# Four attention layers, a modulated pooling-attention block and product-key experts

A Trainium2 kernel in raw Bass, and a series of changes to it. Each change is traced through the code, then its result is given.

Weights arrive by DMA in chunks of two pieces; ACT copies each piece into `w_hi`, DVE writes the remainder into `w_lo`, and PE multiplies both, with `piece_hi`, `piece_lo` and `piece_used` counting the pieces. PE fills pairs of PSUM banks that ACT and DVE empty, counted in `evac_act` and `evac_dve`. In the expert layer ACT applies Gelu to the first table's products and writes them to `hidden`. DVE's `one_hot` then builds `hot1` and `hot2` for four tokens at a time in two slots, PE's `gates` multiplies them into bank 4 or 5, and `gate_hidden` multiplies the result into `hidden`. This runs as 64 steps for each half of the keys, ordered by `hot_ready`, `g_full` and `g_taken`, while the splits stay a few pieces ahead of PE.

## The inputs

The reference program's inputs, by name, type and shape:

~~~text
x: float32 [1, 256, 1024]
ln_g: float32 [4, 1024]
ln_b: float32 [4, 1024]
mla_w_in: float32 [2, 1024, 1696]
mla_q_norm: float32 [2, 384]
mla_w_q_up: float32 [2, 384, 1536]
mla_kv_norm: float32 [2, 256]
mla_w_kv_up: float32 [2, 256, 2048]
mla_w_out: float32 [2, 1024, 1024]
swa_w_in: float32 [1, 1024, 2560]
swa_sinks: float32 [1, 16]
swa_w_out: float32 [1, 1024, 1024]
fox_w_in: float32 [1, 1024, 4112]
fox_b_f: float32 [1, 16]
fox_w_out: float32 [1, 1024, 1024]
c_2: float32 [1, 1024]
w_ada_2: float32 [1, 1024, 6144]
b_ada_2: float32 [1, 6144]
norm_mix_g_2: float32 [1, 1024]
w_in_2: float32 [1, 1024, 4096]
pool_w_2: float32 [1, 4, 128, 128]
pool_scale_2: float32 [1, 512]
w_branch_pool_2: float32 [1, 512, 1024]
w_branch_attn_2: float32 [1, 512, 1024]
w_out_2: float32 [1, 1024, 1024]
norm_ffn_g_2: float32 [1, 1024]
peer_wq_2: float32 [1, 1024, 2048]
peer_sub_keys_2: float32 [1, 8, 2, 128, 128]
peer_u_2: float32 [1, 16384, 1024]
peer_v_2: float32 [1, 16384, 1024]
norm_final_g_2: float32 [1024]
~~~

## The kernel

This version passes the check below. Parts that the changes do not touch are left out, as marked.

~~~python
import concourse.bass as bass
import numpy as np
from concourse import mybir
from contextlib import ExitStack
F32 = mybir.dt.float32
F32R = mybir.dt.float32r
U32 = mybir.dt.uint32
ALU = mybir.AluOpType
ACT = mybir.ActivationFunctionType
AX = mybir.AxisListType
P = 128
S = 256
B = S // P
D = 1024
KD = D // P
DEPTH = 4
ALPHA = float((2 * DEPTH) ** 0.25)
LN_EPS = 1e-5
RMS_EPS = 1e-6
NEG = -1e30
HEADS = 16
HD = 64
Q_RANK, KV_RANK, ROPE = 384, 256, 32
MLA_DK = HD + ROPE
MLA_IN = Q_RANK + KV_RANK + ROPE + D
LATENT = Q_RANK + KV_RANK
MLA_GATE = LATENT + ROPE
SWA_KV = 4
SWA_GROUP = HEADS // SWA_KV
WINDOW = 128
MOBA_HEADS = 8
AW = MOBA_HEADS * HD
ROT = HD // 4
POOL_WINDOWS = (2, 4, 8, 16)
PG = len(POOL_WINDOWS)
PEER_HEADS = 8
GT = 4
NKEYS = 128
TOPK = 16
HK = PEER_HEADS * TOPK
COLS = 512
CK = 4
CHUNK = CK * COLS
PIECE = CHUNK // 2
PACE = 15
PK = CK // 2
RAW = 2
RING = 4
PAIRS = 2
ARENA = NKEYS * S
X_TOK = 22528
REST = X_TOK + B * D
KEPT = [("ident", P), ("iota", NKEYS), ("zeros", P)]
TABLES = KEPT + [("causal", 384), ("band", 384), ("dist", 384), ("tri", P), ("ones", P),
                 ("mcos", 32), ("msin", 32), ("bcos", 16), ("bsin", 16), ("headrow", HEADS)]
KEPT_W = sum(n for _, n in KEPT)
TABLE_W = sum(n for _, n in TABLES)
# ... lines 58 to 94 left out
class Unit:
    def __init__(self, plan, kind, dst, how, ktiles=KD, cols=COLS, pieces=0, k0=0, col0=0, tiles=4, width=P, pair=None):
        self.kind, self.dst, self.how = kind, dst, how
        self.ktiles, self.cols, self.pieces, self.k0, self.col0 = ktiles, cols, pieces, k0, col0
# ... lines 99 to 116 left out
def build(nc, x_in, stream, table_in, bands_in, ln_in, mla_norm_in, sinks_in, wf_in, bf_in, c_in, bada_in, g2_in,
          pool_w_in, pool_scale_in, aug_in, keys_in, x_spill, gate_spill, out):
    n_chunks = stream.shape[0]
    with ExitStack() as ctx:
        def sb(name, shape, dt=F32):
            return ctx.enter_context(nc.sbuf_tensor(name, shape, dt))
        def sem(name):
            return ctx.enter_context(nc.semaphore(name))
# ... lines 125 to 151 left out
        banks = ctx.enter_context(nc.psum_tensor("banks", [P, 8, COLS], F32))
        def const(name):
            names = [n for n, _ in TABLES]
            a = sum(n for _, n in TABLES[:names.index(name)])
            n = dict(TABLES)[name]
            if a < KEPT_W:
                return kept[:, a:a + n]
            return arena[:, REST + a - KEPT_W:REST + a - KEPT_W + n]
# ... lines 160 to 167 left out
        def bank_of(unit, part):
            return banks[:, 2 * unit.pair + part, :]
# ... lines 170 to 208 left out
        def split_turn_units(tiles, t_at=0):
            return turn_units(None, tiles, how=SPLIT2, t_at=t_at)
        def token_units(dst, width, how=COPY2, pieces=4, **k):
            return [Unit(plan, "token", [dst[:, b, c:min(c + COLS, width)] for b in range(B)], how,
                         cols=min(COLS, width - c), pieces=pieces, **k) for c in range(0, width, COLS)]
# ... lines 214 to 219 left out
        for l in range(DEPTH):
            kind = ("mla", "swa", "fox")[l % 3]
            L = dict(kind=kind, l=l)
# ... lines 223 to 231 left out
            elif kind == "swa":
                L["q"] = feature_units(attn["qT"], KD)
                L["kv"] = [Unit(plan, "mixed", [attn["kT"][:, 0:2], attn["v"][:, :, 0:256]], COPY2, pieces=4)]
                L["gate"] = token_units(attn["gate"], D, SILU2)
                L["oT"] = split_turn_units(KD)
            else:
                L["f"] = [Unit(plan, "own", [forget[:, :, :]], [("dve", "add_bias")])]
                L["q"] = feature_units(attn["qT"], KD)
# ... lines 240 to 242 left out
                L["cum"] = [Unit(plan, "own", [cum[:, :, :]], [("dve", "copy")])]
                L["cumT"] = [Unit(plan, "own", [None], [("dve", "cumT")])]
                L["oT"] = split_turn_units(KD)
            L["out"] = residual_units()
            layers.append(L)
        M = dict(kind="moba", l=DEPTH)
        M["ada"] = [Unit(plan, "own", [moba["mod"][:, s, c * COLS:(c + 1) * COLS]], [("dve", "add")], pieces=4)
                    for s in range(6) for c in range(2)]
        M["hT"] = split_turn_units(KD)
# ... lines 252 to 261 left out
        M["pool"] = [Unit(plan, "token", [moba["m"][:, b, c * COLS:(c + 1) * COLS] for b in range(B)], [("dve", "gate_pool")] * 2,
                          ktiles=4, pieces=2, col0=c) for c in range(2)]
        M["attn"] = [Unit(plan, "token", [moba["m"][:, b, c * COLS:(c + 1) * COLS] for b in range(B)], [("dve", "gate_attn")] * 2,
                          ktiles=4, pieces=2, k0=4, col0=c) for c in range(2)]
        M["mT"] = split_turn_units(KD)
        M["out"] = [Unit(plan, "token", [x_tok[:, b, c:c + COLS] for b in range(B)], [("dve", "gate1")] * 2, col0=c, pieces=4)
                    for c in range(0, D, COLS)]
        E = {}
        E["hT"] = split_turn_units(KD)
        E["q"] = feature_units(peer["qT"], 2 * PEER_HEADS)
        E["scores"] = [Unit(plan, "own", [peer["scores"][:, b, 4 * j:4 * j + 4] for b in range(B)], COPY2) for j in range(4)]
        E["pick"] = [Unit(plan, "turn", [hidx[:, 0:2], hidx[:, 2:3]], COPY2, tiles=3, pair=3)]
        x_loaded, tables_loaded, ln_loaded, norm_loaded = sem("x_loaded"), sem("tables_loaded"), sem("ln_loaded"), sem("norm_loaded")
        spilled, keys_loaded, end_loaded = sem("spilled"), sem("keys_loaded"), sem("end_loaded")
        piece_hi, piece_lo, hidden_hi, hidden_lo = sem("piece_hi"), sem("piece_lo"), sem("hidden_hi"), sem("hidden_lo")
        fox_loaded, moba_loaded, g2_loaded, aug_loaded = sem("fox_loaded"), sem("moba_loaded"), sem("g2_loaded"), sem("aug_loaded")
        chunk_landed = [sem(f"chunk_landed{s}") for s in range(RAW)]
        piece_used, unit_full = sem("piece_used"), sem("unit_full")
        evac_act, evac_dve = sem("evac_act"), sem("evac_dve")
        x_ready = sem("x_ready")
        ln_used = sem("ln_used")
        dve_order, act_order = sem("dve_order"), sem("act_order")
        var_ready, dev_ready = sem("var_ready"), sem("dev_ready")
        squares_ready, latent_ready, gate_silu = sem("squares_ready"), sem("latent_ready"), sem("gate_silu")
        q_roped, k_built = sem("q_roped"), sem("k_built")
        scores_full, scores_taken, max_ready = sem("scores_full"), sem("scores_taken"), sem("max_ready")
        probs_ready, probsT_full, probsT_ready = sem("probs_ready"), sem("probsT_full"), sem("probsT_ready")
        out_full, out_taken = sem("out_full"), sem("out_taken")
        f_abs, f_exp, f_log, aug_ready, aug_used = sem("f_abs"), sem("f_exp"), sem("f_log"), sem("aug_ready"), sem("aug_used")
        c_silu, c_rep, h_ready, merged_ready = sem("c_silu"), sem("c_rep"), sem("h_ready"), sem("merged_ready")
        eps_ready = sem("eps_ready")
        shifted_ready, exp_ready, pick_ready = sem("shifted_ready"), sem("exp_ready"), sem("pick_ready")
        a_taken = sem("a_taken")
        wf_split = sem("wf_split")
        hot_ready, g_full, g_taken = sem("hot_ready"), sem("g_full"), sem("g_taken")
        v_full, back_copied, back_full, rms_ready, stored = sem("v_full"), sem("back_copied"), sem("back_full"), sem("rms_ready"), sem("stored")
        pool_dma = sem("pool_dma")
        evac_sem = {"act": evac_act, "dve": evac_dve}
        def wait_full(eng, unit):
            if unit.pieces:
                eng.wait_ge(piece_used, unit.pieces_done)
            else:
                eng.wait_ge(unit_full, unit.fulls)
        def wait_put(eng, units):
            for e in ("act", "dve"):
                counts = [part[e] for u in units for part in u.part_count if e in part]
                if counts:
                    eng.wait_ge(evac_sem[e], max(counts))
        block = ctx.enter_context(nc.Block())
        n_pieces = 2 * n_chunks
        FIRST_U = n_pieces - 2 * NKEYS
        FIRST_V = n_pieces - NKEYS
        HALF = NKEYS // 2
        @block.sync
        def _(sp):
            sp.dma_start(x_tok, x_in.rearrange("(b p) d -> p b d", p=P)).then_inc(x_loaded, 16)
# ... lines 318 to 330 left out
        def _(pool):
# ... lines 332 to 347 left out
            pool.wait_ge(ln_used, DEPTH)
            load(moba["mod"].rearrange("p a n -> p (a n)"), rows(bada_in), moba_loaded)
            load(moba["pw"], pool_w_in, moba_loaded)
            load(moba["ps"], pool_scale_in, moba_loaded)
            load(moba["c"], c_in, moba_loaded)
            load(moba["bands"].rearrange("p a b n -> p (a b n)"), bands_in, moba_loaded)
            load(gain, rows(g2_in[0]), g2_loaded)
            pool.wait_ge(h_ready, 1)
            load(gain, rows(g2_in[1]), g2_loaded)
            pool.wait_ge(merged_ready, 1)
            load(peer["keys"], keys_in, keys_loaded)
            pool.wait_ge(x_ready, DEPTH + 1)
            pool.dma_start(x_spill, x_tok).then_inc(spilled, 16)
# ... lines 361 to 367 left out
        def _(pe):
            piece = [0]
            def bank_free(unit):
                if unit.n >= PAIRS and unit.pair < PAIRS:
                    wait_put(pe, [plan[unit.n - PAIRS]])
# ... lines 373 to 419 left out
            heads_done = [0]
            def attention(heads, q, k, v, fox=False):
                g0 = heads_done[0]
                def scores(h):
                    g = g0 + h
                    if g >= 2:
                        pe.wait_ge(scores_taken, g - 1)
                    bank = banks[:, 4 + g % 2]
                    qh, kh = q(h), k(h)
                    if fox:
                        pe.wait_ge(aug_ready, h + 1)
                    for cols, qb, n in (((0, P), 0, P), ((P, 3 * P), 1, 2 * P)):
                        mm = pe.matmul(bank[:, cols[0]:cols[1]], qh[:, qb * P:(qb + 1) * P], kh[:, 0:n],
                                       start=(qb == 0), stop=not fox, skip_group_check=True)
                        if fox:
                            r = HD * (h % 2)
                            mm = pe.matmul(bank[:, cols[0]:cols[1]], attn["aug"][r:r + 48, h % 2, qb * P:(qb + 1) * P],
                                           aug[r:r + 48, 1, 0:n], start=False, stop=True, skip_group_check=True)
                    mm.then_inc(scores_full, 1)
                def turn_probs(h):
                    g = g0 + h
                    pe.wait_ge(probs_ready, g + 1)
                    if g >= 1:
                        pe.wait_ge(probsT_ready, g)
                    for c in range(3):
                        mm = pe.transpose(banks[:, 6, c * P:(c + 1) * P], probs[:, g % 2, c * P:(c + 1) * P], ident)
                    mm.then_inc(probsT_full, 1)
                def outputs(h):
                    g = g0 + h
                    pe.wait_ge(probsT_ready, g + 1)
                    if g >= 1:
                        pe.wait_ge(out_taken, g)
                    o = banks[:, 7, 0:2 * HD]
                    pt = probsT[:, g % 2]
                    pe.matmul(o[:, 0:HD], pt[:, 0:P], v(h, 0), start=True, stop=True, skip_group_check=True)
                    pe.matmul(o[:, HD:2 * HD], pt[:, P:2 * P], v(h, 0), start=False, stop=False, skip_group_check=True)
                    pe.matmul(o[:, HD:2 * HD], pt[:, 2 * P:3 * P], v(h, 1), start=False, stop=True,
                              skip_group_check=True).then_inc(out_full, 1)
                for i in range(heads + 2):
                    if i < heads:
                        scores(i)
                    if 1 <= i <= heads:
                        turn_probs(i - 1)
                    if i >= 2:
                        outputs(i - 2)
                heads_done[0] += heads
            pe.wait_ge(x_loaded, 16)
            pe.wait_ge(tables_loaded, 32)
            for L in layers:
# ... lines 469 to 493 left out
                elif L["kind"] == "swa":
                    for u in L["q"] + L["kv"] + L["gate"]:
                        project(u)
                    wait_put(pe, L["q"] + L["kv"])
                    def half(h):
                        return HD * (h // SWA_GROUP % 2)
                    attention(HEADS,
                              lambda h: attn["qT"][half(h):half(h) + HD, h // 8 * 4 + h % 4],
                              lambda h: attn["kT"][half(h):half(h) + HD, h // 8],
                              lambda h, b: attn["v"][:, b, HD * (h // SWA_GROUP):HD * (h // SWA_GROUP + 1)])
                    o = attn["o"]
                else:
                    pe.wait_ge(wf_split, 1)
                    unit = L["f"][0]
# ... lines 508 to 519 left out
                    o2 = bank_of(unit, 0)
                    pe.matmul(o2[:, 0:HEADS], const("tri"), forget[:, 0], start=True, stop=True, skip_group_check=True)
                    pe.matmul(o2[:, HEADS:2 * HEADS], const("ones"), forget[:, 0], start=False, stop=False, skip_group_check=True)
                    pe.matmul(o2[:, HEADS:2 * HEADS], const("tri"), forget[:, 1], start=False, stop=True,
                              skip_group_check=True).then_inc(unit_full, 1)
                    wait_put(pe, [unit])
# ... lines 526 to 530 left out
                    wait_put(pe, L["q"] + L["k"] + L["v"])
                    attention(HEADS, lambda h: attn["qT"][HD * (h % 2):HD * (h % 2 + 1), h // 2],
                              lambda h: attn["kT"][HD * (h % 2):HD * (h % 2 + 1), h // 2],
                              lambda h, b: attn["v"][:, b, HD * h:HD * (h + 1)], fox=True)
# ... lines 535 to 538 left out
                wait_put(pe, L["oT"])
                for u in L["out"]:
                    project(u)
            pe.wait_ge(c_rep, 1)
            for u in M["ada"]:
                bank_free(u)
                for k in range(KD):
                    if k % PK == 0:
                        w = take_piece()
                    mm = parts_product(bank_of(u, 0), [c[:, k:k + 1].broadcast_to([P, P]) for c in (c_hi, c_lo)],
                                       [x[:, k % PK] for x in w], k == 0, k == KD - 1)
                    if k % PK == PK - 1:
                        drop_piece(mm)
            pe.wait_ge(h_ready, 1)
            for u in M["hT"]:
                turn(u, moba["h"])
            wait_put(pe, M["hT"])
            for u in M["u"] + M["q"] + M["k"] + M["v"] + M["gates"]:
                project(u)
            unit = M["diffT"][0]
            bank_free(unit)
            wait_put(pe, M["u"])
            for g in range(PG):
                for b in range(B):
                    mm = pe.matmul(bank_of(unit, g // 2)[:, (g % 2) * S:(g % 2 + 1) * S], moba["u"][:, b, g * P:(g + 1) * P],
                                   moba["bands"][:, b, g], start=(g % 2 == 0 and b == 0), stop=(b == B - 1), skip_group_check=True)
            mm.then_inc(unit_full, 1)
            wait_put(pe, [unit])
            unit = M["mixT"][0]
            bank_free(unit)
            for g in range(PG):
                mm = pe.matmul(bank_of(unit, g // 2)[:, (g % 2) * S:(g % 2 + 1) * S], moba["pw"][:, g], moba["diffT"][:, g],
                               start=(g % 2 == 0), stop=True, skip_group_check=True)
            mm.then_inc(unit_full, 1)
            pe.wait_ge(q_roped, 3)
            for u in M["qT"]:
                turn(u, moba["q"])
            pe.wait_ge(k_built, 3)
            for u in M["kT"]:
                turn(u, moba["k"])
            wait_put(pe, M["qT"] + M["kT"] + M["v"])
            attention(MOBA_HEADS, lambda h: moba["qT"][HD * (h % 2):HD * (h % 2 + 1), h // 2],
                      lambda h: moba["kT"][HD * (h % 2):HD * (h % 2 + 1), h // 2],
                      lambda h, b: moba["v"][:, b, HD * h:HD * (h + 1)])
# ... lines 583 to 605 left out
            for j4, u in enumerate(E["scores"]):
                bank_free(u)
                for b in range(B):
                    for j in range(4):
                        mm = pe.matmul(bank_of(u, b)[:, j * P:(j + 1) * P], peer["qT"][:, 4 * j4 + j, b * P:(b + 1) * P],
                                       peer["keys"][:, (4 * j4 + j) * NKEYS:(4 * j4 + j + 1) * NKEYS], start=(j == 0), stop=True,
                                       skip_group_check=True)
                mm.then_inc(unit_full, 1)
            assert piece[0] == FIRST_U and FIRST_U % RING == 0
            def first_table(j, s):
                pe.wait_ge(piece_lo, FIRST_U + j + s + 1)
                pe.wait_ge(a_taken, j + s + 1)
                w = [x[:, s].rearrange("p (k n) -> p k n", n=P) for x in (w_hi, w_lo)]
# ... lines 619 to 621 left out
            def gates(m, s):
                pe.wait_ge(hot_ready, m + s + 1)
                pe.wait_ge(g_taken, m + s + 1)
                for t in range(GT):
                    mm = pe.matmul(banks[:, 4 + s % 2, t * HALF:(t + 1) * HALF], hot2[:, s % 2, t], hot1[:, s % 2, t],
                                   start=(t == 0), stop=True, skip_group_check=True)
                mm.then_inc(g_full, 1)
# ... lines 629 to 645 left out
            with pe.Fori(0, HALF // RING) as i:
                for s in range(RING):
                    first_table(RING * i + HALF, s)
                    gates(RING * i, s)
            pe.wait_ge(a_taken, NKEYS + RING)
            for q in range(4):
                for half in range(2):
                    pe.matmul(banks[:, q, half * 2 * P:(half + 1) * 2 * P], const("zeros"), kept[:, 0:2 * P], start=(half == 0),
                              stop=True, skip_group_check=True)
            with pe.Fori(0, HALF // RING) as i:
                for s in range(RING):
                    second_table(RING * i, s)
                    gates(RING * i + HALF, s)
            with pe.Fori(0, HALF // RING) as i:
                for s in range(RING):
                    second_table(RING * i + HALF, s)
            pe.wait_ge(back_copied, 2)
            for b in range(B):
                for d in range(KD):
                    mm = pe.transpose(banks[:, 4 + 2 * b + d // 4, (d % 4) * P:(d % 4 + 1) * P],
                                      backT[:, d, b * P:(b + 1) * P], ident)
                mm.then_inc(back_full, 1)
        @block.scalar
        def _(act):
            order = [0]
            def link(ins):
                order[0] += 1
                ins.then_inc(act_order, 1)
                act.wait_ge(act_order, order[0])
            done = [0]
            def split_piece(p, s):
                act.wait_ge(chunk_landed[s // 2], 4 * p + 16)
                act.activation(w_hi[:, s], raw[:, s // 2, (s % 2) * PIECE:(s % 2 + 1) * PIECE], ACT.Copy).then_inc(piece_hi, 1)
            def split_ahead(unit):
                while done[0] < unit.pieces_done + RING:
                    if done[0] >= RING:
                        act.wait_ge(piece_used, done[0] - RING + 1)
                    split_piece(done[0] // RING * RING, done[0] % RING)
                    done[0] += 1
            def evacuate(unit):
                split_ahead(unit)
                evacuate_only(unit)
            def evacuate_only(unit):
                for part, (engine, how) in enumerate(unit.how):
                    if engine == "dve":
                        continue
                    wait_full(act, unit)
                    dst = unit.dst[part]
                    if how == "split":
                        dst = xT_hi[:, dst[0]:dst[1]]
                    if how == "pool_scale":
                        for t in range(2):
                            ins = act.activation(xT_hi[:, dst[0] + t], bank_of(unit, part)[:, t * S:(t + 1) * S], ACT.Copy,
                                                 scale=moba["ps"][:, dst[0] + t:dst[0] + t + 1])
                        ins.then_inc(evac_act, 1)
                        continue
                    n = int(np.prod(dst.shape[1:]))
                    src = bank_of(unit, part)[0:dst.shape[0], 0:n]
                    if len(dst.shape) == 3:
                        src = src.rearrange("p (a n) -> p a n", a=dst.shape[1])
                    fn = {"copy": ACT.Copy, "split": ACT.Copy, "silu": ACT.Silu, "sigmoid": ACT.Sigmoid}[how]
                    act.activation(dst, src, fn).then_inc(evac_act, 1)
            heads_done = [0]
            def attention(heads, kind):
                g0 = heads_done[0]
                for i in range(heads + 1):
                    if i < heads:
                        g = g0 + i
                        act.wait_ge(max_ready, g + 1)
                        if g >= 2:
                            act.wait_ge(probsT_full, g - 1)
                        if g >= 4:
                            act.wait_ge(out_taken, g - 3)
                        if kind == "swa":
                            act.activation(sink_exp[:, g % 4], neg_max[:, g % 4], ACT.Exp, bias=sink[:, i:i + 1])
                        for b, (lo, hi) in enumerate(((0, P), (P, 3 * P))):
                            ins = act.activation(probs[:, g % 2, lo:hi], s_sb[:, g % 2, lo:hi], ACT.Exp,
                                                 bias=neg_max[:, g % 4, b:b + 1], accum_out=row_sum[:, g % 4, b:b + 1])
                        ins.then_inc(probs_ready, 1)
                    if i >= 1:
                        g = g0 + i - 1
                        act.wait_ge(probsT_full, g + 1)
                        if g >= 2:
                            act.wait_ge(out_full, g - 1)
                        act.activation(probsT[:, g % 2], banks[:, 6, 0:384], ACT.Copy).then_inc(probsT_ready, 1)
                heads_done[0] += heads
            def deviation(n, scale, eps, src):
                act.wait_ge(var_ready, n)
# ... lines 734 to 736 left out
            for L in layers:
                for u in L["xT"]:
                    evacuate(u)
                if L["kind"] == "mla":
                    for u in L["w_in"]:
                        evacuate(u)
# ... lines 743 to 751 left out
                    for u in L["cT"] + L["q_up"] + L["kv_up"] + L["qT"] + L["kT"]:
                        evacuate(u)
                elif L["kind"] == "swa":
                    act.wait_ge(fox_loaded, 48)
                    for u in L["q"] + L["kv"] + L["gate"]:
                        evacuate(u)
                else:
                    act.wait_ge(f_abs, 1)
                    link(act.activation(forget_t[:, 2], forget_t[:, 1], ACT.Exp, scale=-1.0))
                    act.activation(forget_t[:, 2], forget_t[:, 2], ACT.Ln, bias=1.0).then_inc(f_exp, 1)
                    for u in L["q"] + L["k"] + L["v"] + L["gate"]:
                        evacuate(u)
                attention(HEADS, L["kind"])
                for u in L["oT"] + L["out"]:
                    evacuate(u)
                root += 1
                deviation(root, 1.0, 4, mean_var[:, :, 1])
            act.wait_ge(moba_loaded, 80)
            act.activation(moba["cs"], moba["c"], ACT.Silu).then_inc(c_silu, 1)
            for u in M["ada"]:
                evacuate(u)
            def mean_square(x):
# ... lines 774 to 790 left out
            def gelu(j, s):
                act.wait_ge(piece_used, FIRST_U + j + s + 1)
                split_piece(FIRST_U + j + RING, s)
                act.activation(hidden[:, bass.ds(j + s, 1)].rearrange("p a t -> p (a t)"), banks[:, s, 0:S],
                               ACT.Gelu).then_inc(a_taken, 1)
            def split_hidden(j, s):
                act.activation(xT_hi[:, s], hidden[:, bass.ds(j + s, 1)].rearrange("p a t -> p (a t)"), ACT.Copy).then_inc(hidden_hi, 1)
            def refill(j, s, pieces, rows):
                act.wait_ge(piece_used, FIRST_V + j + s + 1)
                if pieces:
# ... lines 801 to 837 left out
        def _(dve):
            order = [0]
            def link(ins):
                order[0] += 1
                ins.then_inc(dve_order, 1)
                dve.wait_ge(dve_order, order[0])
# ... lines 844 to 849 left out
            def split_rest(s):
                dve.tensor_tensor(w_lo[:, s], raw[:, s // 2, (s % 2) * PIECE:(s % 2 + 1) * PIECE], w_hi[:, s].bitcast(F32),
                                  ALU.subtract).then_inc(piece_lo, 1)
            def split_next():
                dve.wait_ge(piece_hi, done[0] + 1)
                split_rest(done[0] % RING)
                done[0] += 1
# ... lines 857 to 860 left out
            def evacuate_only(unit):
                for part, (engine, how) in enumerate(unit.how):
                    if engine == "act":
                        continue
                    wait_full(dve, unit)
                    dst = unit.dst[part]
                    bank = bank_of(unit, part)
                    if engine == "both":
                        dve.wait_ge(evac_act, unit.part_count[part]["act"])
                        lo, hi = dst
                        if how == "split":
                            ins = dve.tensor_tensor(xT_lo[:, lo:hi], bank[:, 0:(hi - lo) * S].rearrange("p (a n) -> p a n", a=hi - lo),
                                                    xT_hi[:, lo:hi].bitcast(F32), ALU.subtract)
                        else:
                            for t in range(2):
                                ins = dve.scalar_tensor_tensor(out=xT_lo[:, lo + t], in0=bank[:, t * S:(t + 1) * S],
                                                               scalar=moba["ps"][:, lo + t:lo + t + 1],
                                                               in1=xT_hi[:, lo + t].bitcast(F32), op0=ALU.mult, op1=ALU.subtract)
                        ins.then_inc(evac_dve, 1)
                        continue
                    if how == "cumT":
                        dve.wait_ge(aug_loaded, 16)
                        for r in (0, HD):
                            dve.tensor_scalar(aug[r + 32:r + 32 + HEADS, 0], bank[0:HEADS, 0:S], 8.0, None, ALU.mult)
                            ins = dve.tensor_scalar(aug[r:r + HEADS, 1], bank[0:HEADS, 0:S], -8.0, None, ALU.mult)
                        ins.then_inc(evac_dve, 1)
                        continue
                    n = int(np.prod(dst.shape[1:]))
                    src = bank[0:dst.shape[0], 0:n]
                    if len(dst.shape) == 3:
                        src = src.rearrange("p (a n) -> p a n", a=dst.shape[1])
                    if how == "copy":
                        ins = dve.tensor_copy(dst, src)
                    elif how == "residual":
                        ins = dve.scalar_tensor_tensor(out=dst, in0=dst, scalar=ALPHA, in1=src, op0=ALU.mult, op1=ALU.add)
                    elif how == "add_bias":
                        ins = dve.tensor_tensor(dst, src, bf[:, :].unsqueeze(1).broadcast_to([P, B, HEADS]), ALU.add)
                    elif how == "add":
                        ins = dve.tensor_tensor(dst, src, dst, ALU.add)
                    elif how == "gate_pool":
                        c = unit.col0 * COLS
                        ins = dve.tensor_tensor(dst, src, moba["gates"][:, part, c:c + COLS], ALU.mult)
                    elif how == "gate_attn":
                        dve.wait_ge(evac_dve, unit.part_count[part]["dve"] - 1)
                        c = D + unit.col0 * COLS
                        link(dve.tensor_tensor(gated[:, 0], src, moba["gates"][:, part, c:c + COLS], ALU.mult))
                        ins = dve.tensor_tensor(dst, dst, gated[:, 0], ALU.add)
                    elif how == "gate1":
                        dve.wait_ge(evac_dve, unit.part_count[part]["dve"] - 1)
                        link(dve.tensor_tensor(gated[:, 0], src, moba["mod"][:, 2, unit.col0:unit.col0 + COLS], ALU.mult))
                        ins = dve.tensor_tensor(dst, dst, gated[:, 0], ALU.add)
                    ins.then_inc(evac_dve, 1)
            heads_done = [0]
            gated = s_sb[:, :, :].rearrange("p a n -> p (a n)")[:, 0:COLS].unsqueeze(1)
            def attention(heads, kind, scale, o, gate):
                g0 = heads_done[0]
                def scale_mask(h):
                    g = g0 + h
                    bias = const("causal")
                    if kind == "fox":
                        if h >= 2:
                            dve.wait_ge(scores_full, g - 1)
                        r = HD * (h % 2)
                        dve.tensor_scalar(attn["aug"][r:r + 48, h % 2], aug[r:r + 48, 0], const("headrow")[r:r + 48, h:h + 1], None,
                                          ALU.mult).then_inc(aug_ready, 1)
                    if kind == "swa":
                        link(dve.scalar_tensor_tensor(out=attn["bias"][:, h % 2], in0=const("dist"),
                                                      scalar=-float(2.0 ** (-8.0 * (h + 1) / HEADS)), in1=const("band"),
                                                      op0=ALU.mult, op1=ALU.add))
                        bias = attn["bias"][:, h % 2]
                    dve.wait_ge(scores_full, g + 1)
                    if g >= 2:
                        dve.wait_ge(probs_ready, g - 1)
                    ins = dve.scalar_tensor_tensor(out=s_sb[:, g % 2], in0=banks[:, 4 + g % 2, 0:384], scalar=scale, in1=bias,
                                                   op0=ALU.mult, op1=ALU.add)
                    ins.then_inc(scores_taken, 1)
                    dve.wait_ge(scores_taken, g + 1)
                    dve.tensor_reduce(neg_max[:, g % 4, 0:1], s_sb[:, g % 2, 0:P], AX.X, ALU.max, negate=True)
                    b = dve.tensor_reduce(neg_max[:, g % 4, 1:2], s_sb[:, g % 2, P:3 * P], AX.X, ALU.max, negate=True)
                    if kind == "swa":
                        link(b)
                        b = dve.tensor_scalar(neg_max[:, g % 4], neg_max[:, g % 4], neg_sink[:, h:h + 1], None, ALU.min)
                    b.then_inc(max_ready, 1)
                def normalise(h):
                    g = g0 + h
                    dve.wait_ge(probs_ready, g + 1)
                    r = row_sum[:, g % 4]
                    if kind == "swa":
                        link(dve.tensor_tensor(r, r, sink_exp[:, g % 4], ALU.add))
                    link(dve.reciprocal(r, r))
                    dve.wait_ge(out_full, g + 1)
                    for b in range(B):
                        src = banks[:, 7, b * HD:(b + 1) * HD]
                        if gate is None:
                            ins = dve.tensor_scalar(o[:, b, h * HD:(h + 1) * HD], src, r[:, b:b + 1], None, ALU.mult)
                        else:
                            ins = dve.scalar_tensor_tensor(out=o[:, b, h * HD:(h + 1) * HD], in0=src, scalar=r[:, b:b + 1],
                                                           in1=gate[:, b, h * HD:(h + 1) * HD], op0=ALU.mult, op1=ALU.mult)
                    ins.then_inc(out_taken, 1)
                for i in range(heads + 2):
                    if i < heads:
                        scale_mask(i)
                    if i >= 2:
                        normalise(i - 2)
                heads_done[0] += heads
# ... lines 966 to 1088 left out
            dve.tensor_tensor(c_lo[:, :], moba["cs"], c_hi[:, :].bitcast(F32), ALU.subtract).then_inc(c_rep, 1)
            dve.wait_ge(moba_loaded, 80)
            for u in M["ada"]:
                evacuate(u)
            wait_put(dve, M["ada"])
            dve.wait_ge(g2_loaded, 16)
            modulate(moba["h"], gain, moba["mod"][:, 1], moba["mod"][:, 0])
# ... lines 1096 to 1136 left out
            for b in range(B):
                J = 2 * PEER_HEADS
# ... lines 1139 to 1164 left out
                full = [P, PEER_HEADS, TOPK, TOPK]
                link(dve.tensor_tensor(square, halves[:, :, 0].unsqueeze(3).broadcast_to(full),
                                       halves[:, :, 1].unsqueeze(2).broadcast_to(full), ALU.add))
                pace(22)
                for lo in (0, 8):
# ... lines 1170 to 1182 left out
                wide = [P, PEER_HEADS, TOPK]
                dve.tensor_tensor(peer_exp[:, b], cv[:, b], cv[:, b, :, 0:1].broadcast_to(wide), ALU.subtract).then_inc(shifted_ready, 1)
                flat = ci[:, b].rearrange("p h k -> p (h k)")
                note(dve.tensor_scalar(cpart[:, 0], flat, 4, None, ALU.logical_shift_right))
                link(dve.tensor_scalar(cpart[:, 1], flat, 15, None, ALU.bitwise_and))
                link(dve.tensor_copy(cpf, cpart))
                eq = peer["eq"].rearrange("p h (k a) -> p h k a", k=TOPK)
                for side in range(2):
                    at = cpf[:, side].rearrange("p (h k) -> p h k", k=TOPK)
                    link(dve.tensor_tensor(eq, at.unsqueeze(3).broadcast_to(full),
                                           iota16.unsqueeze(1).unsqueeze(1).broadcast_to(full), ALU.is_equal))
                    pace(22)
                    link(dve.tensor_tensor(eq, eq, index_halves[:, :, side].unsqueeze(2).broadcast_to(full), ALU.mult))
                    pace(22)
                    link(dve.tensor_reduce(peer["pick"][:, b, side].rearrange("p (h k) -> p h k", k=TOPK), eq, AX.X, ALU.add))
                    pace(22)
            while done[0] < FIRST_U + RING + HALF:
                split_next()
            for b in range(B):
                wide = [P, PEER_HEADS, TOPK]
                dve.wait_ge(exp_ready, b + 1)
                link(dve.tensor_reduce(small[:, 16 + 8 * b:24 + 8 * b], peer_exp[:, b], AX.X, ALU.add))
                link(dve.reciprocal(small[:, 16 + 8 * b:24 + 8 * b], small[:, 16 + 8 * b:24 + 8 * b]))
                dve.tensor_tensor(peer["pick"][:, b, 2].rearrange("p (h k) -> p h k", k=TOPK), peer_exp[:, b],
                                  small[:, 16 + 8 * b:24 + 8 * b].unsqueeze(2).broadcast_to(wide), ALU.mult).then_inc(pick_ready, 1)
            for u in E["pick"]:
                evacuate_only(u)
            wait_put(dve, E["pick"])
            def one_hot(half, t0, s):
                for t in range(GT):
                    dve.tensor_scalar(hot1[:, s % 2, t], const("iota")[:, half * HALF:(half + 1) * HALF],
                                      hidx[:, 0, bass.ds(t0 + t, 1)], hidx[:, 2, bass.ds(t0 + t, 1)], ALU.is_equal, ALU.mult)
                for t in range(GT):
                    ins = dve.tensor_scalar(hot2[:, s % 2, t], const("iota"), hidx[:, 1, bass.ds(t0 + t, 1)], None, ALU.is_equal)
                ins.then_inc(hot_ready, 1)
            def gate_hidden(half, m, s):
                dve.wait_ge(g_full, half * HALF + m + s + 1)
                mine = hidden[:, half * HALF:(half + 1) * HALF, bass.ds(GT * m + GT * s, GT)]
                dve.tensor_tensor(mine, mine, banks[:, 4 + s % 2, 0:GT * HALF].rearrange("p (t n) -> p n t", t=GT),
                                  ALU.mult).then_inc(g_taken, 1)
            def rest_of_piece(p, s):
                dve.wait_ge(piece_hi, p + s + 1)
                split_rest(s)
            def rest_of_hidden(j, s):
                dve.wait_ge(hidden_hi, j + s + 1)
                dve.tensor_tensor(xT_lo[:, s], hidden[:, bass.ds(j + s, 1)].rearrange("p a t -> p (a t)"), xT_hi[:, s].bitcast(F32),
                                  ALU.subtract).then_inc(hidden_lo, 1)
            def gate_half(half, first_piece, rows):
                def step(i, s, more, ahead):
                    rest_of_piece(first_piece + RING * i + RING, s)
                    if ahead:
                        rest_of_hidden(RING * i + RING, s)
                    if more:
                        one_hot(half, GT * RING * i + GT * s + GT, s + 1)
                    gate_hidden(half, RING * i, s)
                one_hot(half, 0, 0)
                with dve.Fori(0, HALF // RING - 1) as i:
                    for s in range(RING):
                        step(i, s, True, rows)
                for s in range(RING):
                    step(HALF // RING - 1, s, s < RING - 1, False)
            dve.sem_inc(g_taken, 2)
            dve.wait_ge(a_taken, HALF + RING)
            gate_half(0, FIRST_U + HALF, False)
            dve.wait_ge(a_taken, NKEYS + RING)
            for s in range(RING):
                rest_of_hidden(0, s)
            gate_half(1, FIRST_V, True)
            for s in range(RING):
                rest_of_hidden(HALF, s)
            with dve.Fori(0, HALF // RING - 1) as i:
                for s in range(RING):
                    rest_of_piece(FIRST_V + HALF + RING * i + RING, s)
                    rest_of_hidden(RING * i + HALF + RING, s)
            dve.wait_ge(piece_used, n_pieces)
            dve.tensor_copy(backT[:, 4:8], banks[:, 2:4].rearrange("p q (a t) -> p (q a) t", a=2)).then_inc(back_copied, 1)
            dve.wait_ge(end_loaded, 48)
            for b in range(B):
                dve.wait_ge(back_full, b + 1)
                flat = banks[:, 4 + 2 * b:6 + 2 * b].rearrange("p q n -> p (q n)")
                link(dve.tensor_tensor(y_end[:, b], flat, gate2, ALU.mult))
                link(dve.tensor_tensor(x_end[:, b], x_end[:, b], y_end[:, b], ALU.add))
            dve.sem_inc(x_ready, 1)
            inverse_root()
            for b in range(B):
                dve.scalar_tensor_tensor(out=y_end[:, b], in0=x_end[:, b], scalar=small[:, 2 + b:3 + b], in1=final_gain,
                                         op0=ALU.mult, op1=ALU.mult).then_inc(rms_ready, 1)
def lay_out(a):
    chunks = []
    def product(w, tiles=KD, cols=None):
        n = w.shape[1]
        for c in range(0, n, COLS):
# ... lines 1275 to 1288 left out
    w = a["swa_w_in"][0]
    heads = [8 * (i // 4) + 4 * f + i % 4 for i in range(8) for f in range(2)]
    product(w[:, 0:D].reshape(D, HEADS, HD)[:, heads].reshape(D, D))
    product(w[:, D:])
    product(a["swa_w_out"][0])
# ... lines 1294 to 1307 left out
def kernel(**inputs):
# ... lines 1309 to 1331 left out
    args = {name: nc.dram_tensor(name, value.shape, F32, kind="ExternalInput").ap() for name, value in arrays.items()}
    out = nc.dram_tensor("out", (1, S, D), F32, kind="ExternalOutput").ap()
    x_spill = nc.dram_tensor("x_spill", (P, B, D), F32, kind="Internal").ap()
    gate_spill = nc.dram_tensor("gate_spill", (P, D), F32, kind="Internal").ap()
# ... lines 1336 to 1339 left out
~~~

## The check

Each version is built for the chip and then run in the instruction-level simulator with its race detector on. The run must end, and the outputs must be finite and agree with the reference within bounds. A version can fail by a data race (a PSUM bank conflict among them), a semaphore race, a deadlock, NaN or inf, wrong values, a read of memory that it has not written, or a refusal by the build. The simulator fills memory that was never written with NaN and refuses most reads of bytes that still belong to an earlier tile.

## Change 1, to the kernel above

~~~diff
--- before.py
+++ after.py
@@ -293,6 +293,7 @@
         shifted_ready, exp_ready, pick_ready = sem("shifted_ready"), sem("exp_ready"), sem("pick_ready")
         a_taken = sem("a_taken")
         wf_split = sem("wf_split")
+        key_matched = sem("key_matched")
         hot_ready, g_full, g_taken = sem("hot_ready"), sem("g_full"), sem("g_taken")
         v_full, back_copied, back_full, rms_ready, stored = sem("v_full"), sem("back_copied"), sem("back_full"), sem("rms_ready"), sem("stored")
         pool_dma = sem("pool_dma")
@@ -1208,13 +1209,15 @@
             for u in E["pick"]:
                 evacuate_only(u)
             wait_put(dve, E["pick"])
-            def one_hot(half, t0, s):
-                for t in range(GT):
-                    dve.tensor_scalar(hot1[:, s % 2, t], const("iota")[:, half * HALF:(half + 1) * HALF],
-                                      hidx[:, 0, bass.ds(t0 + t, 1)], hidx[:, 2, bass.ds(t0 + t, 1)], ALU.is_equal, ALU.mult)
-                for t in range(GT):
-                    ins = dve.tensor_scalar(hot2[:, s % 2, t], const("iota"), hidx[:, 1, bass.ds(t0 + t, 1)], None, ALU.is_equal)
-                ins.then_inc(hot_ready, 1)
+            def one_hot(half, m, s):
+                picks = [hidx[:, side, bass.ds(GT * m + GT * s, GT)].unsqueeze(2) for side in range(3)]
+                mine = [P, GT, HALF]
+                keys = const("iota").unsqueeze(1)
+                dve.tensor_tensor(hot2[:, s % 2], keys.broadcast_to([P, GT, NKEYS]), picks[1].broadcast_to([P, GT, NKEYS]), ALU.is_equal)
+                dve.tensor_tensor(hot1[:, s % 2], keys[:, :, half * HALF:(half + 1) * HALF].broadcast_to(mine),
+                                  picks[0].broadcast_to(mine), ALU.is_equal).then_inc(key_matched, 1)
+                dve.wait_ge(key_matched, half * HALF + m + s + 1)
+                dve.tensor_tensor(hot1[:, s % 2], hot1[:, s % 2], picks[2].broadcast_to(mine), ALU.mult).then_inc(hot_ready, 1)
             def gate_hidden(half, m, s):
                 dve.wait_ge(g_full, half * HALF + m + s + 1)
                 mine = hidden[:, half * HALF:(half + 1) * HALF, bass.ds(GT * m + GT * s, GT)]
@@ -1229,12 +1232,12 @@
                                   ALU.subtract).then_inc(hidden_lo, 1)
             def gate_half(half, first_piece, rows):
                 def step(i, s, more, ahead):
+                    if more:
+                        one_hot(half, RING * i, s + 1)
+                    gate_hidden(half, RING * i, s)
                     rest_of_piece(first_piece + RING * i + RING, s)
                     if ahead:
                         rest_of_hidden(RING * i + RING, s)
-                    if more:
-                        one_hot(half, GT * RING * i + GT * s + GT, s + 1)
-                    gate_hidden(half, RING * i, s)
                 one_hot(half, 0, 0)
                 with dve.Fori(0, HALF // RING - 1) as i:
                     for s in range(RING):
~~~

The change builds each `one_hot` with three whole-group `tensor_tensor` passes ordered by a new semaphore, `key_matched`, and moves `one_hot` and `gate_hidden` ahead of the splits in `step`. Two things are to be checked: whether each `key_matched` wait equals the matches issued by then in both halves, and whether `g_full` can reach the value `gate_hidden` awaits before that step's `rest_of_piece` and `rest_of_hidden` run.

`one_hot` raises `key_matched` once per call, on the pass that writes the match into `hot1`. `gate_half` calls it once at (0, 0), then in 15 trips of four steps and in three of the last four: 1 + 60 + 3 = 64 calls a half. The call in step n = 4i + s is number 64·half + n + 2, and its wait, given `RING * i` and `s + 1`, is the same number. The opening call of half 1 is number 65 and awaits 65. Each wait covers exactly its own match.

`gate_hidden` of step n in half 0 needs `gates` step n, which PE issues behind `first_table(RING * i + HALF, s)`. That awaits `piece_lo` at `FIRST_U` + 65 + n; earlier splits left `FIRST_U` + 68 + n. Those splits came from `gelu` calls through 63 + n; with the four extra counts that `pe.wait_ge(a_taken, NKEYS + RING)` implies, these calls bring `a_taken` to 68 + n, against 65 + n awaited. `hot_ready` has at least n + 1 and `g_taken` n + 2, against n + 1 each. In half 1 the pieces split stay four ahead of `second_table(RING * i, s)`, and so do the `hidden` rows until all 64 of the first half are split. The moved splits serve later tables only.

Verdict: it passes the check.

Result: the version passed the check.

## Change 2, to the kernel above

~~~diff
--- before.py
+++ after.py
@@ -293,6 +293,7 @@
         shifted_ready, exp_ready, pick_ready = sem("shifted_ready"), sem("exp_ready"), sem("pick_ready")
         a_taken = sem("a_taken")
         wf_split = sem("wf_split")
+        key_matched = sem("key_matched")
         hot_ready, g_full, g_taken = sem("hot_ready"), sem("g_full"), sem("g_taken")
         v_full, back_copied, back_full, rms_ready, stored = sem("v_full"), sem("back_copied"), sem("back_full"), sem("rms_ready"), sem("stored")
         pool_dma = sem("pool_dma")
@@ -1229,12 +1230,12 @@
                                   ALU.subtract).then_inc(hidden_lo, 1)
             def gate_half(half, first_piece, rows):
                 def step(i, s, more, ahead):
+                    if more:
+                        one_hot(half, RING * i, s + 1)
+                    gate_hidden(half, RING * i, s)
                     rest_of_piece(first_piece + RING * i + RING, s)
                     if ahead:
                         rest_of_hidden(RING * i + RING, s)
-                    if more:
-                        one_hot(half, GT * RING * i + GT * s + GT, s + 1)
-                    gate_hidden(half, RING * i, s)
                 one_hot(half, 0, 0)
                 with dve.Fori(0, HALF // RING - 1) as i:
                     for s in range(RING):
~~~

The change declares a semaphore `key_matched` and moves `one_hot` and `gate_hidden` to the front of `step`, calling `one_hot` with `RING * i` as its second argument. Two things are to be checked: whether `g_full` can reach the value `gate_hidden` awaits before that step's splits run, and whether the `t0` given to `one_hot` is the first of the `GT` tokens whose `hidden` columns the matching `gate_hidden` multiplies.

In step n = 4i + s of half 0, PE reaches `gates` behind `first_table(RING * i + HALF, s)`, which awaits `piece_lo` at `FIRST_U` + 65 + n. Earlier splits have already left it at `FIRST_U` + 68 + n, and in half 1 the pieces split stay four ahead of `second_table(RING * i, s)`, as do the `hidden` rows until all 64 of the first half are split. `hot_ready` and `g_taken` also cover n + 1, so `g_full` rises without that step's splits. `key_matched` is declared and never used.

`one_hot(half, t0, s)` still takes a token as its second argument and reads `hidx[:, 0, bass.ds(t0 + t, 1)]` for t from 0 to 3. The call passes `RING * i`, which is 4i. Its slot feeds `gates` step n + 1, whose result `gate_hidden` multiplies into `hidden` columns starting at 4(n + 1) = 16i + 4s + 4.

At i = 0, s = 0 the gates of tokens 0 to 3 go into columns 4 to 7; at i = 15, s = 2 tokens 60 to 63 go into columns 252 to 255. Only `one_hot(half, 0, 0)` matches, so 252 of 256 tokens are weighted with another token's picks.

Verdict: it gives wrong values.

Result: the version gave wrong values.

~~~text
output 0 (1, 256, 1024): relative error 1.057e+00 (under 2e-2 is asked for); farthest at (0, 203, 16): -36.079933166503906 for 58.70389938354492
~~~

## Change 3, to the kernel above

~~~diff
--- before.py
+++ after.py
@@ -1229,6 +1229,9 @@
                                   ALU.subtract).then_inc(hidden_lo, 1)
             def gate_half(half, first_piece, rows):
                 def step(i, s, more, ahead):
+                    if more:
+                        one_hot(half, RING * i, s + 1)
+                    gate_hidden(half, RING * i, s)
                     rest_of_piece(first_piece + RING * i + RING, s)
                     if ahead:
                         rest_of_hidden(RING * i + RING, s)
~~~

The change adds a call of `one_hot` and a call of `gate_hidden` at the front of `step`, leaving the existing calls at its end. Two things are to be checked: whether `hot_ready` and `g_taken` rise exactly once for each `gates` step that PE counts, and whether each slice of `hidden` is multiplied exactly once, by gates built from its own tokens.

PE's `gates` counts one `hot_ready` per step: `pe.wait_ge(hot_ready, m + s + 1)`. In half 0 DVE's `one_hot(half, 0, 0)` raises it to 1. In `step` with i = 0, s = 0, the new front call `one_hot(half, RING * i, s + 1)` writes slot 1 of `hot1` and `hot2` and raises it to 2. `gate_hidden` then waits for `g_full` at 1, and `rest_of_piece` follows.

PE's `gates` step 1 needs `hot_ready` 2 and `g_taken` 2; the first is there, and `dve.sem_inc(g_taken, 2)` gave the second. `first_table(64, 1)` before it needs `piece_lo` at `FIRST_U` + 66, and `FIRST_U` + 68 were split. PE may therefore be reading `hot1[:, 1, 0]` when the old `one_hot` at the end of the same step writes slot 1 again. DVE has awaited only `g_full` 1, which covers step 0. Nothing orders that read and this write.

At the second place, each `hidden` slice is multiplied twice, and the front call's `t0` of 4i names wrong tokens. The wrong tokens show only in the final outputs, whereas the race arises in the first step.

Verdict: it fails with a data race.

Result: the version failed with a data race.

~~~text
RaceCondition: Single-core race (core 0)
WRITE(scratch) without proper synchronization with prior op READ(scratch) which is PE instruction #5828, but this WRITE is only synchronized with PE instructions through #5803.
Prior Instruction I-5482 :  PE Matmult wait:S[g_taken]>=R[PE_tmp_5478] out=[dt.float32@banks_set+2560:[[4096, 128], [1, 64]]] in=[dt.float32@scratch_set+256:[[2304, 128], [1, 64]], dt.float32@scratch_set+1024:[[2304, 128], [1, 128]]] start_tensor_calc=True stop_tensor_calc=True tile_size=(128, 128) tile_position=(0, 0) 
[cut]
~~~
